# A change to a kernel

A Trainium2 kernel in raw Bass. Each change is traced through the code before it is run; then its result is given, and at the end why.

## The inputs

From the reference program:

~~~python
D_MODEL = 1024
BATCH = 1
SEQ = 256
DEPTH = 2
N_A = DEPTH // 2
N_B = DEPTH - N_A
M_HEADS = 4
M_DQK = 128
M_DV = D_MODEL // M_HEADS
M_CHUNK = 64
M_SPLITS = [M_HEADS * M_DQK, 2 * M_HEADS * M_DQK, 2 * M_HEADS * M_DQK + M_HEADS * M_DV,
            2 * M_HEADS * M_DQK + 2 * M_HEADS * M_DV, 2 * M_HEADS * M_DQK + 2 * M_HEADS * M_DV + M_HEADS]
M_IN = 2 * M_HEADS * M_DQK + 2 * M_HEADS * M_DV + 2 * M_HEADS
A_HEADS = 8
A_DH = D_MODEL // A_HEADS
ROT_DIM = A_DH // 4
ROPE_THETA = 500000.0
MOBA_BLOCK = 256
MOBA_TOPK = 3
Q_BLOCK = 128
D_FF = 2816
CONV_W = 3
EPS = 1e-6
D_CONV = 512
CONV_WIDTH = 31
N_HEADS = 8
D_HEAD_OUT = 64
D_ATTN = N_HEADS * D_HEAD_OUT
D_MIX = D_CONV + D_ATTN
Q_LORA = 256
KV_LORA = 128
N_IDX_HEADS = 8
D_IDX = 64
TOPK_MAX = 256
N_BUCKETS = 32
MAX_DISTANCE = 128
SPLIT_SIZES = (D_CONV, D_CONV, D_CONV, Q_LORA, KV_LORA, D_IDX, N_IDX_HEADS, D_ATTN)
D_IN_PROJ = sum(SPLIT_SIZES)
_drawn_inputs = setup_inputs
def setup_inputs(seed=0):
    out = dict(first_inputs(seed))
    for name, value in second_inputs(seed + 1).items():
        if name != "x":
            out[name + "_2"] = value
    return out
def setup_inputs(seed=0):
    import zlib
    import numpy as np
    out = dict(_drawn_inputs(seed))
    spreads = {}
    factors = {'kv_norm': 3.752,
     'k_norm': 4.663,
     'b_norm': 5.331,
     'b_q_norm': 4.8,
     'f_conv_b': 2.697,
     'conv_b_2': 3.037,
     'conv_ln_b_2': 4.277,
     'conv_ln_g_2': 2.87,
     'q_norm_g_2': 3.891,
     'kv_norm_g_2': 4.371,
     'g_post_2': 2.717}
    for name, (base, spread) in spreads.items():
        noise = np.random.default_rng([zlib.crc32(name.encode()), seed]).standard_normal(out[name].shape)
        drawn = base * np.exp(spread * noise) if base else spread * noise
        out[name] = __import__('jax').numpy.asarray(drawn.astype(out[name].dtype))
    for name, factor in factors.items():
        out[name] = (out[name] * factor).astype(out[name].dtype)
    return out
~~~

## The kernel

This version passes the check below. Parts that the changes do not touch are left out, as marked.

~~~python
from contextlib import ExitStack
import numpy as np
import concourse.bass as bass
from concourse import mybir
F32 = mybir.dt.float32
ALU = mybir.AluOpType
ACT = mybir.ActivationFunctionType
AX = mybir.AxisListType
P = 128
T = 256
TB = T // P
D = 1024
# ... lines 13 to 84 left out
def model(nc, I, out):
    with ExitStack() as ctx:
# ... lines 87 to 89 left out
        def S(name):
            if name not in sems:
                sems[name] = ctx.enter_context(nc.semaphore(name))
            return sems[name]
# ... lines 94 to 102 left out
        ones = sb("ones", [P, T])
# ... lines 104 to 110 left out
        pb = [ctx.enter_context(nc.psum_tensor(f"bank{i}", [P, 512], F32)) for i in range(8)]
# ... lines 112 to 259 left out
        ring_count, before = [], []
# ... lines 261 to 287 left out
        def _(sp):
# ... lines 289 to 380 left out
        def _(pool):
            nc.gpsimd.memset(ones[:, :], 1.0).then_inc(S("preset"), 1)
            nc.gpsimd.memset(sml[:, 180:181], EPS).then_inc(S("preset"), 1)
            nc.gpsimd.memset(work[0:8, 12160:12288], NEG).then_inc(S("preset"), 1)
        @block.scalar
        def _(act):
# ... lines 387 to 453 left out
            act.wait_ge(S("preset"), 3)
# ... lines 455 to 751 left out
                        .then_inc(S("gates_out"), 1)
                attend(l)
                act.wait_ge(S("yn_done"), l + 1)
                nc.scalar.activation(b_ysq, b_yn, ACT.Square).then_inc(S("ynsq_done"), 1)
                root(root_no(l, VAR), sums_on_pe(l, VAR), logs(l, VAR), pb[3][:, 0:T], D_CONV)
                tables(SILU)
                for c in range(CC):
                    act.wait_ge(S("z_done"), CC * l + c + 1)
                    nc.scalar.activation(b_z[:, c, :], b_z[:, c, :], ACT.Silu,
                                         bias=col("conv_ln_b_2", 4 * l + c)).then_inc(S("zs_done"), 1)
                act.wait_ge(S("gates_cp"), 2 * l + 2)
                nc.scalar.activation(y2[:, 0:4, :], y2[:, 0:4, :], ACT.Silu).then_inc(S("conv_gate"), 1)
                tables(LN_EXP)
                for b in range(TB):
                    for j in range(2):
                        if l == b == j == 1:
                            for m, bank in enumerate((pb[MIX_BANK[1][1]], pb[LAST_BANK])):
                                product(act, 62 + m)
                                nc.scalar.activation(sq[:, 6 + m, :], bank[:, 0:T], ACT.Square,
                                                     accum_out=sml[:, 3 + 13 * m:4 + 13 * m]).then_inc(S("out_sq"), 1)
                            act.wait_ge(S("out_sq"), 9)
                            roots_of_ms[0] += 1
                            act.wait_ge(S("ms_done"), roots_of_ms[0])
                            act.wait_ge(S("rstd_done"), root_no(l, OUT) + b)
                            after(link(nc.scalar.activation(sml[:, 7:8], sml[:, 16:17], ACT.Ln,
                                                            scale=1.0 / D, bias=sml[:, 17:18])))
                            guess(root_no(l, OUT) + b, sml[:, 7:8], sml[:, 9:10])
                            continue
                        if b == 0:
                            act.wait_ge(S("mix_done"), 2 * l + j + 1)
                        else:
                            product(act, 45 + 16 * l + 2 * j)
                        bank = pb[MIX_BANK[j][b]][:, :]
                        nc.scalar.activation(sq[:, 4 * j + 2 * b:4 * j + 2 * b + 2, :].rearrange("p a b -> p (a b)"), bank,
                                             ACT.Square, accum_out=sml[:, 2 * j + b:2 * j + b + 1])\
                            .then_inc(S("out_sq"), 1)
                        if j == 1:
                            act.wait_ge(S("out_sq"), 4 * l + 2 * b + 2)
                            roots_of_ms[0] += 1
                            act.wait_ge(S("ms_done"), roots_of_ms[0])
                            act.wait_ge(S("rstd_done"), root_no(l, OUT) + b)
                            after(link(nc.scalar.activation(sml[:, 6 + b:7 + b], sml[:, 2 + b:3 + b], ACT.Ln,
                                                            scale=1.0 / D, bias=sml[:, 4 + b:5 + b])))
                            guess(root_no(l, OUT) + b, sml[:, 6 + b:7 + b], sml[:, 8 + b:9 + b])
                        if l == 0:
                            nc.scalar.activation(b_ytok[:, b, 512 * j:512 * j + 512], bank, ACT.Copy)\
                                .then_inc(S("out_cp"), 1)
            for l in range(DEPTH):
                layer(l)
            act.wait_ge(S("out_ready"), OUT_BY_ACT + 1)
            lo, hi = OUT_PARTS[1][OUT_BY_ACT - 2]
            act.dma_start(out[0, P:T, lo:hi], h_tok[:, 1, lo:hi]).then_inc(S("stored"), 16)
        @block.tensor
        def _(pe):
            mm = nc.tensor.matmul
            def feat(n, bank, x, w=None, nk=DC, chunks=2, at=0, x_ready=None, last_of_slot=True):
                w = slot8(n) if w is None else w
                arrived(pe, n)
                for c in range(chunks):
                    for k in range(nk):
                        if c == 0 and x_ready is not None:
                            x_ready(k)
                        last = mm(bank[:, T * c:T * (c + 1)], w[:, k, at + P * c:at + P * (c + 1)], x[:, k, :],
                                  start=(k == 0), stop=(k == nk - 1))
                return last.then_inc(S("product"), 1) if last_of_slot else last
            def token(n, bank, x, x_ready=None):
                arrived(pe, n)
                for b in range(TB):
                    for k in range(DC):
                        if b == 0 and x_ready is not None:
                            x_ready(k)
                        last = mm(bank[:, T * b:T * (b + 1)], x[:, k, P * b:P * (b + 1)], slot8(n)[:, k, :],
                                  start=(k == 0), stop=(k == DC - 1))
                last.then_inc(S("product"), 1)
            def ss(n, bank, src=None):
                pe.wait_ge(S("sum_done"), n)
                mm(bank, ones[:, 0:P], sq[:, 0, :] if src is None else src, start=True, stop=True).then_inc(S("ss_done"), 1)
            def token_rstd(bank):
                for b in range(TB):
                    last = nc.tensor.transpose(bank[:, P * b:P * (b + 1)], rstd[:, P * b:P * (b + 1)], ident)
                last.then_inc(S("rcol_turned"), 1)
# ... lines 833 to 842 stand in the diff
                        pe.wait_ge(S("ring0" if k1 == DC else f"first_w{m}"), 16)
                pe.wait_ge(S("xg_ready"), k + 1)
                for c in range(2):
                    last = mm(pb[0][:, T * c:T * (c + 1)], slot8(0)[:, k, P * c:P * (c + 1)], xg[:, k, :],
                              start=(k == 0 and c == 0), stop=(k == DC - 1), skip_group_check=True)
            last.then_inc(S("product"), 1)
            for k in range(DC):
                if k % 4 == 0:
                    pe.wait_ge(S(("second_w", "ring1")[k // 4]), 16)
                for c in range(2):
                    last = mm(pb[1][:, T * c:T * (c + 1)], slot8(1)[:, k, P * c:P * (c + 1)], xg[:, k, :],
                              start=(k == 0 and c == 0), stop=(k == DC - 1), skip_group_check=True)
            last.then_inc(S("product"), 1)
            x11, x12, x21, x22 = xg[:, 0:4, 0:P], xg[:, 0:4, P:T], xg[:, 4:8, 0:P], xg[:, 4:8, P:T]
            def factors(p, i):
                val, gate = [slot8(n) for n in M_PAIRS[p]]
                return ((val[:, 0:4], x11), (val[:, 4:8], x21), (m_s2[p % 2], m_t[1]), (m_s1[p % 2], m_t[0]),
                        (gate[:, 0:4], m_t[2]), (m_sl[p % 2], x22), (gate[:, 4:8], m_t[3]))[i]
            def by_features(p, c, banks, which):
                for i in which:
                    w, x = factors(p, i)
                    dst = pb[banks[0]][:, P * i:P * i + P] if i < 3 else pb[banks[1]][:, P * (i - 3):P * (i - 2)]
                    for k in range(4):
                        last = mm(dst, w[:, k, P * c:P * (c + 1)], x[:, k, :], start=(k == 0), stop=(k == 3))
                return last
            def by_tokens(p, i, dst):
                w, x = factors(p, i)
                for k in range(4):
                    last = mm(dst, x[:, k, :], w[:, k, :], start=(k == 0), stop=(k == 3))
                return last
            def sums_ready(p):
                pe.wait_ge(S("s_ready"), p + 1)
                pe.wait_ge(S("t_ready"), 1)
            arrived(pe, 2)
            for c in range(2):
                by_features(0, c, K_BANK[c], (0, 1))
            pe.wait_ge(S("t_ready"), 1)
            arrived(pe, 3)
            for c in range(2):
                by_features(0, c, K_BANK[c], (6,))
            sums_ready(0)
            for c in range(2):
                by_features(0, c, K_BANK[c], (2,)).then_inc(S("three_done"), 1)
                last = by_features(0, c, K_BANK[c], (3, 4, 5))
                if c == 0:
                    last.then_inc(S("seven_done"), 1)
                else:
                    last.then_inc(S("product"), 2)
            pe.wait_ge(S("gw_in"), 48)
            for k in range(DC):
                o = 64 * (k % 2)
                last = mm(pb[7][o:o + 64, T:2 * T], m_gw[:, k, :], xg[:, k, :], start=(k < 2), stop=(k >= DC - 2),
                          skip_group_check=True)
            last.then_inc(S("m_gate_proj"), 1)
            pe.wait_ge(S("m_raw"), 1)
            ss(1, pb[2][:, 0:T])
            pe.wait_ge(S("const_in"), 32)
            mm(pb[3][0:8, 0:3 * P], sml[0:BUCKETS, 161:169], pc("bucket", 3 * P)[0:BUCKETS, :],
               start=True, stop=True).then_inc(S("rowsT_done"), 1)
            half = (slice(0, T), slice(T, 2 * T))
            arrived(pe, 4)
            first, second, third, fourth = [pb[i] for i in V_BANK[0]]
            by_tokens(1, 0, first[:, half[0]])
            pe.wait_ge(S("m_raw"), 2)
            by_tokens(1, 1, second[:, half[0]])
            arrived(pe, 5)
            pe.wait_ge(S("rows_done"), 1)
            by_tokens(1, 6, fourth[:, half[1]])
            sums_ready(1)
            by_tokens(1, 2, second[:, half[1]]).then_inc(S("three_done"), 1)
            by_tokens(1, 3, third[:, half[0]])
            by_tokens(1, 4, third[:, half[1]])
            pe.wait_ge(S("rstd_done"), 1)
            token_rstd(pb[2])
            by_tokens(1, 5, fourth[:, half[0]]).then_inc(S("product"), 2)
            head_row = pc("head_row", 4 * P)[0:4, :]
            def spread(h, banks, row, sem):
                last = mm(pb[banks[h // 2]][:, T * (h % 2):T * (h % 2 + 1)], head_row[:, P * h:P * (h + 1)], row,
                          start=True, stop=True)
                if h % 2:
# ... lines 923 to 1463 left out
        def _(dve):
# ... lines 1465 to 1500 left out
                v.tensor_tensor(sq[:, 0, :], sq[:, 0, :], sq[:, 1, :], ALU.add).then_inc(S("sum_done"), 1)
# ... lines 1502 to 1669 left out
            then(v.tensor_tensor_scan(B, ones[0:4, :], lf, 0.0, ALU.mult, ALU.add))
# ... lines 1671 to 2013 left out
            def layer(l):
# ... lines 2015 to 2025 left out
                def taps(channels, rounds):
                    for _ in range(rounds):
# ... lines 2028 to 2062 left out
                v.tensor_tensor(sq[:, 1, :], sq[:, 1, :], sq[:, 0, :], ALU.add).then_inc(S("sum_done"), 1)
# ... lines 2064 to 2111 left out
                for _ in range(TOPK // 8):
# ... lines 2113 to 2315 left out
~~~

## The check

Each version is built for the chip and then run in the instruction-level simulator with its race detector on. The run must end, and the outputs must be finite and agree with the reference within bounds. A version can fail by a data race, a semaphore race, a deadlock, NaN or inf, wrong values, a read of memory that it has not written, or a refusal by the build. The simulator fills memory that was never written with NaN and refuses most reads of bytes that still belong to an earlier tile. The race detector takes semaphore waits and drains, with what follows from them, as order. Queue order serves between TensorE's matmuls and transposes, except in the row-tile case below; on another engine it does not order a compute instruction's write after an earlier compute instruction's read, whatever the distance. It also counts as data races, when nothing orders them, two engines on one PSUM bank and 32-partition quadrant, reads included; two matmuls from different row tiles of one tiling mode into one bank and quadrant; and two Pool instructions in which different Q7 cores both read or both write the same 16 partitions, the cores being counted from each operand's start partition. A wait on an engine's compute instruction covers its earlier compute instructions. Most reads of SBUF or PSUM bytes last written under another tensor's name are refused, padding included.

## Change 1, to the kernel above

~~~diff
--- before.py
+++ after.py
@@ -833,10 +833,6 @@
             def xg_ready(base):
                 return lambda k: pe.wait_ge(S("xg_ready"), base + k + 1)
             pe.wait_ge(S("preset"), 1)
-            def idle(n):
-                for _ in range(n):
-                    mm(pb[5][:, 0:T], ones[:, 0:P], ones[:, :], start=True, stop=True)
-            idle(4)
             for k in range(DC):
                 for m, (k0, k1) in enumerate(FIRST):
                     if k == k0:
~~~

### Trace

1. There is one hunk, in the tensor block before the first projection. It deletes `def idle(n)` and `idle(4)`. Those were four matmuls into `pb[5][:, 0:T]` (bank 5, columns 0 to 255, 128 partitions), reading `ones[:, 0:P]` as stationary operand and `ones[:, :]` as moving operand, each with `start=True, stop=True`. No semaphore is waited on or raised in the removed lines. `pe.wait_ge(S("preset"), 1)` stays, and so does `xg_ready`.

2. Waits and increments that leave with the block: the loop body was only `mm(pb[5][:, 0:T], ones[:, 0:P], ones[:, :], start=True, stop=True)`, with no `.then_inc`. Counts of `product`, `ss_done`, `three_done`, `seven_done` and the rest are therefore unchanged. The first `product` increment was, and is, the last matmul of the `pb[0]` loop (k = 7, c = 1). The second is the last of the `pb[1]` loop. No waiting engine can be left short by this edit.

3. Does a later read of `ones` lose its order? Pool writes it with `nc.gpsimd.memset(ones[:, :], 1.0).then_inc(S("preset"), 1)`, the first of three increments. The tensor engine still passes `pe.wait_ge(S("preset"), 1)` before everything printed after it. The next printed reader is `ss(1, pb[2][:, 0:T])`, which runs `mm(bank, ones[:, 0:P], sq[:, 0, :], ...)`. Its order after the memset comes from that same retained wait.

4. Is the `preset` wait itself sound with three increments? They all come from Pool, and the wait for 1 is met by the first, on `ones`. The scalar block's `act.wait_ge(S("preset"), 3)` asks for all three. Neither was altered, and no new increment can meet either.

5. Could the first real matmuls now start too early? For k = 0 the queue still goes through the wait on `ring0` or `first_w{m}` for 16, then `pe.wait_ge(S("xg_ready"), k + 1)` = 1, then c = 0 into `pb[0][:, 0:256]` and c = 1 into `pb[0][:, 256:512]`. At k = 4 the `xg_ready` value is 5, and at k = 7 it is 8. The removed matmuls held no data of these; weights and `xg` are gated by semaphores and not by elapsed time. This closes for any schedule.

6. Accumulation bits: in `pb[0]`, `start=(k == 0 and c == 0)` clears the whole bank's bits, so c = 1 at k = 0 overwrites. The Trainium skill's PSUM page says that a `first_mm` matmul clears the bits of the whole 2 KiB bank on the quadrants written, and only that bank. Thus `idle` affected bits in bank 5 alone, and banks 0, 1 and 7 see no difference.

7. Does a later user of bank 5 need those cleared bits or the value 128 left there? The idle matmuls cleared bank 5's bits and set them again on columns 0 to 255. A later group without `start` on those columns would have added onto 128, a wrong sum, so no right result there leaned on it. Columns 256 to 511 were left with bits clear; a group there without any `start` in the bank could have depended on that. The printed helpers `feat`, `token`, `by_features`, `by_tokens`, `ss` and `spread` all open each region with `start=(k == 0)` or `start=True`. The `skip_group_check` loops open banks 0, 1 and 7 with their own starts. Whether the printed calls of `by_features` and `by_tokens` land on bank 5 depends on `K_BANK` and `V_BANK`, whose values are left out; under these helpers either choice is opened by a start.

8. Could a read of bank 5 now meet never-written NaN? Only a reader covering cells that no real product writes would, and it would have taken in 128s before. No printed line reads `pb[5]` by name. Lines 923 to 1463 are left out, so a padding read is not excluded by print, but nothing points to one.

9. Is the name `idle` still called? No printed line outside the hunk calls it. A call in the left-out tensor lines would raise a NameError while building; none is visible, and the verdict does not rest on one.

10. Bank conflicts: removing four writes to bank 5 only removes accesses, so no new pair on that bank arises. The engine clock may stay cold a little longer, which affects time and not order.

11. Weighing: no count, operand or wait changes. The riskiest point is a hidden dependence on bank 5's contents or bits, closed for the printed groups by `start=(k == 0)`. The `ones` reads are closed by `pe.wait_ge(S("preset"), 1)`. The forecast is that the version passes.

Verdict before the run: it passes the check (chance of passing: 95 in 100).

### Result

The version passed the check. It also gave the right result on a Trainium2 chip.

## Why change 1 passed

A near version failed with a data race:

~~~text
RaceCondition: Single-core race (core 0)
READ(ones) without proper synchronization with prior op WRITE(ones) which is Pool instruction #5, but this READ is only synchronized with Pool instructions through #4.
Prior Instruction I-462 :  PL Memset out=[dt.float32@ones_set:[[256, 128], [1, 256]]] mode=Const constant=1065353216  update:S[preset]++1
Current Instruction I-1716 :  PE Matmult wait:S[sum_done]>=1 out=[dt.float32@bank2_set:[[512, 128], [1, 256]]] in=[dt.float32@sq_set:[[2048, 128], [1, 256]], dt.float32@ones_set:[[256, 128], [1, 128]]] start_tensor_calc=True stop_tensor_calc=True tile_size=(128, 128) tile_position=(0, 0)  update:S[ss_done]++1
~~~

From that version to this one:

~~~diff
--- before.py
+++ after.py
@@ -833,4 +833,5 @@
             def xg_ready(base):
                 return lambda k: pe.wait_ge(S("xg_ready"), base + k + 1)
+            pe.wait_ge(S("preset"), 1)
             for k in range(DC):
                 for m, (k0, k1) in enumerate(FIRST):
~~~

The deleted `idle(4)` only fed bank 5 with products of `ones`, raised no semaphore, and no printed line uses its result. The edit could most easily have broken the order between the Pool write `nc.gpsimd.memset(ones[:, :], 1.0).then_inc(S("preset"), 1)` and the tensor engine's later reads of `ones`. The kept line `pe.wait_ge(S("preset"), 1)` stands ahead of the `k` loop, so it covers `ss(1, pb[2][:, 0:T])`, whose matmul takes `ones[:, 0:P]`.

The near version differs in exactly that one line. Its run stops at I-1716, a PE Matmult that waits on `S[sum_done]>=1`, writes bank2 and reads `ones`, against I-462, the Pool Memset that raises `preset`. The message says the read is synchronized with Pool instructions through #4 only, while the memset is #5. So the other waits, `sum_done` among them, carry no order after the memset. The deciding rule comes from the message together with the stated check: a cross-engine read needs a semaphore wait that reaches the write. The skill's overview also says engines run in parallel and synchronize only through semaphores. The wait looked like part of the warm-up but served `ss` as well. The chip run gave the right result for the passing version; the near version on a chip is not run.

The trace in hindsight. The forecast was right. Step 3 decided it: it named `ss(1, pb[2][:, 0:T])` as the next printed reader of `ones` and closed it with the retained `preset` wait, the same pair the near version's message reports. Step 7 rested partly on left-out values of `K_BANK` and `V_BANK`, step 8 on the left-out lines 923 to 1463, and step 9 on unseen calls of `idle`. The pass settles these for the simulator: the build met no missing name, and no refused read or wrong value came from bank 5. The chip result adds that the outputs there are right without the four matmuls.

To carry over. When warm-up matmuls are deleted, check whether a wait placed before them also orders later reads of the same operand, here the `ones` read in `ss`, and keep it if no other wait reaches the write.
